# A change to a kernel

A Trainium2 kernel in raw Bass. Each change is traced through the code before it is run; then its result is given, and at the end why.

## The inputs

From the reference program:

~~~python
D_MODEL = 1024
BATCH = 1
SEQ = 256
DEPTH = 1
ATT_Q_HEADS = 8
ATT_KV_HEADS = 2
ATT_HEAD_DIM = 64
WINDOW = 128
ATT_BLOCK = 128
GLA_HEADS = 4
GLA_DK = 64
GLA_DV = 128
GLA_GATE_RANK = 16
GLA_GATE_NORMALIZER = 16.0
GLA_CHUNK = 64
N_EXPERTS = 32
TOP_K = 4
D_EXPERT = 1024
SWIGLU_LIMIT = 7.0
SWIGLU_ALPHA = 1.702
MOE_BLOCK = 128
NORM_EPS = 1e-6
ATT_WIDTH = ATT_Q_HEADS * ATT_HEAD_DIM
ATT_KV_WIDTH = ATT_KV_HEADS * ATT_HEAD_DIM
GLA_K_WIDTH = GLA_HEADS * GLA_DK
GLA_V_WIDTH = GLA_HEADS * GLA_DV
MIX_WIDTH = ATT_WIDTH + GLA_V_WIDTH
IN_SPLITS = (ATT_WIDTH, ATT_KV_WIDTH, ATT_KV_WIDTH, GLA_K_WIDTH, GLA_K_WIDTH, GLA_V_WIDTH, GLA_V_WIDTH, GLA_GATE_RANK)
IN_WIDTH = 2 * ATT_WIDTH + 2 * ATT_KV_WIDTH + 2 * GLA_K_WIDTH + 2 * GLA_V_WIDTH + GLA_GATE_RANK - ATT_WIDTH
HEAD_DIM = 64
NSA_HEADS = 4
NSA_W = NSA_HEADS * HEAD_DIM
NSA_CMP_LEN = 32
NSA_CMP_STRIDE = 16
NSA_CMP_HIDDEN = 256
NSA_SEL_BLOCK = 64
NSA_TOPN = 16
NSA_WINDOW = 512
MOBA_HEADS = 4
BIG = 1e9
def setup_inputs(seed=0):
    out = dict(first_inputs(seed))
    for name, value in second_inputs(seed + 1).items():
        if name != "x":
            out[name + "_2"] = value
    for name, value in third_inputs(seed + 2).items():
        if name != "x":
            out[name + "_3"] = value
    return out
def setup_inputs(seed=0):
    import zlib
    import numpy as np
    out = dict(_drawn_inputs(seed))
    spreads = {}
    factors = {'g_post_mix': 2.821,
     'g_post_ffn': 5.619,
     'sinks': 3.042,
     'b_mlp1': 4.62,
     'b_mlp2': 5.574,
     'c_3': 8.0,
     'w_ada_3': 8.0,
     'b_ada_3': 8.0,
     'norm1_3': 8.0,
     'norm2_3': 8.0,
     'w_in_3': 8.0,
     'w_ret_o_3': 8.0,
     'q_norm_3': 8.0,
     'kv_norm_3': 8.0,
     'w_uq_3': 8.0,
     'w_ukv_3': 8.0,
     'w_mla_o_3': 8.0,
     'w_out_3': 8.0,
     'w_grp_3': 8.0,
     'b_grp_3': 64.0,
     'w_exp_3': 8.0,
     'b_exp_3': 64.0,
     'w1_3': 8.0,
     'w3_3': 8.0,
     'w2_3': 8.0,
     'final_norm_3': 7.933}
    for name, (base, spread) in spreads.items():
        noise = np.random.default_rng([zlib.crc32(name.encode()), seed]).standard_normal(out[name].shape)
        drawn = base * np.exp(spread * noise) if base else spread * noise
        out[name] = __import__('jax').numpy.asarray(drawn.astype(out[name].dtype))
    for name, factor in factors.items():
        out[name] = (out[name] * factor).astype(out[name].dtype)
    return out
~~~

## The kernel

This version passes the check below. Parts that the changes do not touch are left out, as marked.

~~~python
from contextlib import ExitStack
import numpy as np
import concourse.bass as bass
from concourse import mybir
F32 = mybir.dt.float32
ALU = mybir.AluOpType
ACT = mybir.ActivationFunctionType
AX = mybir.AxisListType
P = 128
S = 256
NT = S // P
D = 1024
KT = D // P
E1, F1 = 32, 1024
TOP1 = 4
E3, F3, G3, PG3 = 32, 256, 4, 8
# ... lines 17 to 20 left out
SLOTS = 3
EARLY = 2
SLAB = 4096
BANK = 512
# ... lines 25 to 30 left out
C3 = 32
JOBS = 4
QUADS = E3 // JOBS
PASSES3 = QUADS + TOP3 * S // C3
SLOTS3 = JOBS * C3
# ... lines 36 to 120 left out
def build(nc, I, out, rel_scratch):
    first, end, first_slab, release = product_plan()
    landed = landed_plan()
    with ExitStack() as ctx:
# ... lines 125 to 129 left out
        X = sb("X", [P, NT, D])
        H = sb("H", [P, NT, D])
        HTY = sb("HTY", [P, SLAB])
        HT = HTY[:, 0:KT * S].rearrange("p (k s) -> p k s", k=KT)
        Y = HTY[:, KT * S:].rearrange("p (a d) -> p a d", a=NT)
        MOD = sb("MOD", [P, 6, D])
        spare = sb("spare", [P, GVSLOTS * D + 12 * S])
        GV = spare[:, 0:GVSLOTS * D].rearrange("p (v d) -> p v d", v=GVSLOTS)
        BD = spare[:, GVSLOTS * D:GVSLOTS * D + 8 * S].rearrange("p (g h s) -> p g h s", g=4, h=2)
        QL = spare[:, GVSLOTS * D + 8 * S:].rearrange("p (l c i) -> p l c i", l=len(WIDE), c=2)
# ... lines 140 to 152 left out
        wr1 = sb("wr1", [P, KT, E1])
        wr3 = sb("wr3", [P, KT, G3 + E3])
# ... lines 155 to 159 left out
        ps = ctx.enter_context(nc.psum_tensor("ps", [P, 8, BANK], F32))
        def shaped(v, shape):
            names = "abcd"[:len(shape)]
            if len(shape) == 1:
                return v
            return v.rearrange(f"p ({' '.join(names)}) -> p {' '.join(names)}",
                               **{k: s for k, s in zip(names, shape)})
        def carve(base, *shape):
            n = int(np.prod(shape))
            assert base + n <= 13312, (base, shape)
            return shaped(scr[:, base:base + n], shape)
        def borrow(base, *shape):
            n = int(np.prod(shape))
            assert D <= base and base + n <= GVSLOTS * D + 12 * S, (base, shape)
            return shaped(spare[:, base:base + n], shape)
# ... lines 175 to 179 left out
        cvec = shaped(cols[:, 0:16], (2, KT))
# ... lines 181 to 183 left out
        cmp_pe = shaped(cols[:, 32:64], (2, 16))
        csil = shaped(cols[:, 64:80], (2, KT))
# ... lines 186 to 189 left out
        att_stat = [{n: stat[:, 144 + 32 * b + 4 * i:148 + 32 * b + 4 * i]
                     for i, n in enumerate(("max", "shift", "sum", "inv", "sink"))} for b in range(2)]
# ... lines 192 to 208 left out
        m1 = {n: sem("m1_" + n) for n in (
            "counted", "listed", "masked", "pick", "pick_back", "gather", "slots_read", "turn_tokens", "gather_read", "back", "back_read",
            "up", "up_read", "glu", "sig", "hidden", "turn", "turn_read", "gates_turned", "gates_read", "down_read",
# ... lines 212 to 214 left out
        early_landed = slab_landed[SLOTS:]
        m1_landed = [sem(f"m1_landed{i}") for i in range(6)]
        m1_row_landed = sem("m1_row_landed")
        m3 = {n: sem("m3_" + n) for n in (
            "counted", "listed", "masked", "pick", "pick_back", "gather", "gather_read", "sil", "hidden", "turn",
            "turn_read", "down", "down_read", "back", "back_read", "sum", "step")}
        m3_landed = [sem(f"m3_landed{i}") for i in range(6)]
        m3_half_used = [sem(f"m3_half_used{h}") for h in range(2)]
# ... lines 223 to 236 left out
        ada_bias = [scr[0:6 * D // P, col:col + P] for col in (6144, 5120, 8192)]
# ... lines 238 to 240 left out
        places = [ring[:, i, :] for i in range(SLOTS)] + [scr[:, 9216:9216 + SLAB], MOD[:, 2:6, :].rearrange("p m d -> p (m d)")]
# ... lines 242 to 245 left out
        XG, XS, GPT = carve(0, KT, C1), carve(256, S), carve(512, S)
# ... lines 247 to 262 left out
        m1_slabs = [shaped(ring[:, j, :], (2, 2 * F1)) for j in range(3)] + [
            MOD[:, 1:5, :].rearrange("p (k m) d -> p k (m d)", k=2), shaped(HTY[:, :], (4, D)), carve(9216, 4, D)]
        flat_h = H.rearrange("p a d -> p (a d)")
        KL, KN = shaped(flat_h[:, 0:D], (len(WIDE), 2, P)), shaped(flat_h[:, D:2 * D], (len(NARROW), 2, S))
        LD = shaped(HTY[:, 0:8 * S], (2, PART, S))
        AT = shaped(flat_h[:, D:2 * D], (4, S)), shaped(HTY[:, D:D + 4 * P], (4, P))
        NP = shaped(HTY[:, 0:D], (len(NARROW) * NT, 4, P // 2))
        QB, KB, INCL = carve(10496, 2, S), shaped(HTY[:, D + 4 * P:2 * D], (2, S)), carve(11008, P).bitcast(mybir.dt.int32)
        NB = shaped(HTY[:, 0:D], (2, NT, 2, P))
# ... lines 272 to 290 left out
        RV, RG = carve(4096, NT, D), carve(6144, NT, D)
# ... lines 292 to 295 left out
        MG1, MG2 = carve(0, NT, D), MOD[:, 0:2, :]
        QNT, QPE, KNT, VV = carve(0, 8, S), carve(2048, 2, 4, S), carve(4096, 8, S), carve(9472, NT, D)
        YM = carve(0, NT, D)
        def borrow3(base, *shape):
            return borrow(GVSLOTS * D + base, *shape)
        LR, LE = borrow3(0, NT, 36), borrow3(72, NT, 36)
        GE, MASK3 = borrow3(144, NT, E3), borrow3(208, NT, E3)
        LOGITS3, CHOSEN3 = borrow3(272, NT, 49), borrow3(370, NT, 49)
        INGROUP, BEST3 = borrow3(468, NT, 38), borrow3(544, NT, 38)
        TOPG, TOPE = borrow3(620, NT, 8), borrow3(636, NT, 8)
        GSEL, GPEN = borrow3(652, NT, G3), borrow3(660, NT, G3)
        MASKED3 = borrow3(668, 3 * E3)
        EPLACE3 = borrow3(764, NT, E3)
        QCOUNT, QSTEPS, QMORE = borrow3(828, QUADS), borrow3(836, S // C3), borrow3(844, QUADS, S // C3)
        PASSED, START3 = borrow3(908, PASSES3 + 2, QUADS), borrow3(1116, PASSES3 + 2)
        OFFSET3, WORK3 = borrow3(1142, PASSES3 + 2), borrow3(1168, WORK_COLUMNS - COUNT3)
        rcur3, gcur3 = borrow3(1203, NT, JOBS), borrow3(1211, NT, JOBS)
        PICK3, PICKG3 = borrow3(1280, NT, SLOTS3), borrow3(1536, NT, SLOTS3)
        PT3, hT3 = borrow3(1792, S), borrow3(2048, 2, SLOTS3)
        sil3, aS3 = borrow3(2304, F3), borrow3(2560, F3)
# ... lines 316 to 323 stand in the diff
        for t in range(NT):
            for grp in range(2):
                unit("window", t, grp, P * (t + 1), 64)
        for t in range(NT):
            for kind in ("cmp", "sel", "win", "moba"):
                unit(kind, t, 0, NCMP if kind == "cmp" else P * (t + 1), 64)
        for t in range(NT):
            for grp in range(2):
                unit("mla", t, grp, P * (t + 1), P)
        n_window, n_nsa = 4, 8
        def bias_of(u, pair):
            kind, t, grp, nk, _ = units[u]
            if kind == "cmp":
                return BIASC[:, t, 2 * pair:2 * pair + 2, :]
            k0 = S - nk
            if kind in ("sel", "win", "moba"):
                h = (4 if kind == "moba" else 0) + 2 * pair
                return BIAS[:, h:h + 2, k0:S]
            m = window if kind == "window" else causal
            return m[:, k0:S].unsqueeze(1).to_broadcast([P, 2, nk])
# ... lines 344 to 371 left out
        def slot(s, k, n, off=0):
            return shaped(places[place(s)][:, off:off + k * n], (k, n))
# ... lines 374 to 376 left out
        def _(sp):
            at = [0]
            def slab():
                s = at[0]
                at[0] += 1
                if s >= SLOTS + EARLY:
                    sp.wait_ge(product_ready, release[s - SLOTS - (EARLY if s < 2 * SLOTS + EARLY else 0)])
                return s
            def load(s, dst, src):
                sp.dma_start(dst, src).then_inc(slab_landed[place(s)], 16)
            def column_slabs(w, bounds, view=kpn):
                for lo, hi in zip(bounds, bounds[1:]):
                    s = slab()
                    load(s, slot(s, KT, hi - lo), view(w[:, lo:hi]))
            with nc.allow_non_contiguous_dma("short vectors"):
                for dst, src in ((cvec[:, 0, :], I["c"][0].rearrange("(p k) -> p k", k=KT)),
                                 (cvec[:, 1, :], I["c_3"][0].rearrange("(p k) -> p k", k=KT)),
                                 (ada_bias[0], I["b_ada"][0].rearrange("(n c) -> n c", c=P)), (ident[:, :], I["c_ident"])):
                    sp.dma_start(dst, src).then_inc(first_landed, 16)
            sp.dma_start(X[:, :, :], I["x"][0].rearrange("(a p) n -> p a n", p=P)).then_inc(x_landed, 16)
            def ada_view(ap):
                return ap.rearrange("(p k) n -> p k n", k=KT)
            wide = list(range(0, 6 * D + 1, BANK))
# ... lines 400 to 404 left out
            def choice(position):
                return sp.value_load(work[0:1, bass.ds(position + ORDER, 1)], min_val=0, max_val=E1 - 1)
            def expert_slab(e, j, dst=None):
                if j < 4:
                    src = I["w_mlp1"][0][e][2 * P * j:2 * P * (j + 1), :].rearrange("(p k) n -> p k n", p=P)
                    sp.dma_start(m1_slabs[j] if dst is None else dst, src).then_inc(m1_landed[j], 16)
                else:
                    sp.dma_start(m1_slabs[j].rearrange("p (t k) n -> p t k n", t=2),
                                 I["w_mlp2"][0][e][BANK * (j - 4):BANK * (j - 3), :].rearrange("(t p k) n -> p t k n", t=2, p=P))\
                        .then_inc(m1_landed[j], 16)
            def expert_row(e):
                sp.dma_start(b1row[0:P:32, :], I["b_mlp1"][0][bass.ds(e, 1), :].rearrange("e (c n) -> (e c) n", c=4))\
                    .then_inc(m1_row_landed, 16)
            def next_expert(e, begin):
                through = sp.value_load(work[0:1, bass.ds(e + (THROUGH - 1), 1)], min_val=1, max_val=PASSES)
                own = choice(e)
                for j in (2, 3):
                    sp.wait_ge(m1_slab_used[j], through)
                    expert_slab(own, j)
                sp.wait_ge(m1["up"], through)
                expert_row(own)
                for j in (4, 5):
                    sp.wait_ge(m1_slab_used[j], through)
                    expert_slab(own, j)
                if begin:
                    behind = choice(e + 1)
                    for j in range(2):
                        sp.wait_ge(moved[j], e + 1)
                        expert_slab(behind, j, m1_arrivals[j])
            sp.wait_ge(mix_ready, 1)
# ... lines 435 to 437 left out
            sp.wait_ge(product_ready, end["out1"])
            for j in range(2):
                sp.dma_start(m1_slabs[j], I["w_mlp1"][0][0][2 * P * j:2 * P * (j + 1), :].rearrange("(p k) n -> p k n", p=P)).then_inc(early_landed[j], 16)
            expert_slab(0, 2)
            sp.wait_ge(h2_ready, NT)
            expert_slab(0, 3)
            expert_row(0)
            sp.wait_ge(product_ready, end["route1"])
            expert_slab(0, 4)
            sp.wait_ge(m1["counted"], 1)
            with sp.Fori(1, E1 - 1) as e:
                next_expert(e, True)
            next_expert(E1 - 1, False)
            n_passes = sp.value_load(work[0:1, 0:1], min_val=E1, max_val=PASSES)
            sp.wait_ge(m1["up"], n_passes)
# ... lines 453 to 467 left out
            load(s, slot(s, KT, 320), kpn(w3[:, 4480:4800]))
            for half in range(2):
                load(s, slot(s, KT, 64, 2560)[:, :, 32 * half:32 * half + 32],
                     kpn(w3[:, 4736 + 32 * (1 - half):4768 + 32 * (1 - half)]))
            column_slabs(w3, [4800, 5312, 5824, 6336, 6848])
            column_slabs(I["w_ret_o_3"][0], [0, 512, 1024])
            for grp in range(2):
                s = slab()
                load(s, slot(s, 3, 768), kpn(I["w_uq_3"][0][:, 768 * grp:768 * (grp + 1)]))
                pe_cols = kpn(I["w_uq_3"][0]).rearrange("p k (h c) -> p k h c", h=8)
                for half in range(2):
                    dst = shaped(places[place(s)][:, 2304:3072], (3, 4, 64))[:, :, :, 32 * half:32 * half + 32]
                    c = P + 32 * (1 - half)
                    for k in range(3):
                        load(s, dst[:, k], pe_cols[:, k, 4 * grp:4 * grp + 4, c:c + 32])
            s = slab()
            load(s, slot(s, 2, 2048), kpn(I["w_ukv_3"][0]))
            column_slabs(I["w_mla_o_3"][0], [0, 512, 1024])
            column_slabs(I["w_out_3"][0], [0, 512, 1024])
            w1 = I["w1_3"][0].rearrange("g e d f -> (g e) d f")
            w3e = I["w3_3"][0].rearrange("g e d f -> (g e) d f")
            w2 = I["w2_3"][0].rearrange("g e f d -> (g e) f d")
# ... lines 490 to 502 stand in the diff
                    expert_slab(q, j, m3_arrivals[j])
            def next_quad(q, begin, arrivals_first=False):
                through = sp.value_load(work[0:1, bass.ds(q + (THROUGH3 - 1), 1)], min_val=1, max_val=PASSES3)
                sp.wait_ge(m3_half_used[1], through)
                for j in (2, 3):
                    expert_slab(q, j)
                if arrivals_first:
                    arrivals(q + 1)
                sp.wait_ge(m3["down"], through)
                for j in (4, 5):
                    expert_slab(q, j)
                if begin and not arrivals_first:
                    arrivals(q + 1)
            sp.wait_ge(merge_ready, NT)
            for j in range(2):
                expert_slab(0, j, landed=early_landed[j])
            expert_slab(0, 2)
            sp.wait_ge(product_ready, end["out3"])
            for j in (3, 4, 5):
                expert_slab(0, j)
            sp.wait_ge(u2_ready, NT)
            expert_slab(1, 0, m3_arrivals[0])
            sp.wait_ge(product_ready, end["route3"])
            expert_slab(1, 1, m3_arrivals[1])
            sp.wait_ge(m3["counted"], 1)
            next_quad(1, True, arrivals_first=True)
            with sp.Fori(2, QUADS - 1) as q:
                next_quad(q, True)
            next_quad(QUADS - 1, False)
            for a in range(NT):
                sp.wait_ge(final_ready, a + 1)
                sp.dma_start(out[0][P * a:P * (a + 1), :], H[:, a, :]).then_inc(stored, 16)
            sp.wait_ge(stored, 16 * NT)
        @block.gpsimd
        def _(pool):
            n = [0]
            def const(dst, src, landed=consts_landed):
                n[0] += 1
                pool.dma_start(dst, src).then_inc(landed, 16)
# ... lines 542 to 549 left out
            with nc.allow_non_contiguous_dma("short vectors"):
# ... lines 551 to 554 left out
                for i, (area, value) in enumerate(((tab[32:33, :], 1.0), (ones[:, :], 1.0), (BD[:, :, :, :], 0.0),
# ... lines 556 to 558 left out
                pool.wait_ge(slab_landed[place(first_slab["in1"])], landed[first_slab["in1"]])
# ... lines 560 to 590 left out
            pool.dma_start(BIASR, bass.AP(rs.tensor, 0, [[1, P], [BANK, 8], [1, S]])).then_inc(rel_landed, 16)
            with nc.allow_non_contiguous_dma("every sixteenth distance"):
                for t in range(NT):
                    for h in range(4):
                        pool.dma_start(BIASCR[:, t, h, :], bass.AP(rs.tensor, 159 - P * t + BANK * h, [[1, P], [16, NCMP]]))\
# ... lines 596 to 604 left out
            for j in range(2):
                pool.wait_ge(early_landed[j], 16 + 16)
                pool.sem_inc(moved[j], 1)
            pool.wait_ge(m1["counted"], 1)
            with pool.Fori(1, E1) as e:
                through = pool.value_load(work[0:1, bass.ds(e + (THROUGH - 1), 1)], min_val=1, max_val=PASSES)
                for j in range(2):
                    pool.wait_ge(m1_landed[j], 16 * e)
                    pool.wait_ge(m1_slab_used[j], through)
                    pool.sem_inc(moving, 1)
                    pool.tensor_copy(m1_slabs[j], m1_arrivals[j]).then_inc(moved[j], 1)
            pool.wait_ge(m1["sum"], 1)
            pool.dma_start(cw2, I["nsa_cmp_w2_2"][0].rearrange("a (c p) n -> p a c n", p=P)).then_inc(block2_params_landed, 16)
            pool.dma_start(pww, kpn(I["conv_pw_w_2"][0])).then_inc(block2_params_landed, 16)
            pool.dma_start(convrow, I["conv_dw_w_2"][0]).then_inc(block2_params_landed, 16)
            for kv in range(2):
                pool.dma_start(cmp_b1[kv], I["nsa_cmp_b1_2"][0][kv:kv + 1, :]).then_inc(block2_params_landed, 16)
            pool.dma_start(ada_bias[1], I["b_ada_3"][0].rearrange("(n c) -> n c", c=P)).then_inc(block2_params_landed, 16)
            for area in (BD, KN):
                pool.memset(area, 0.0).then_inc(zeros_again, 1)
            for v in range(4, 8):
                vector(v)
            pool.wait_ge(mix_ready, 2)
            pool.dma_start(ada_bias[2], I["b_ada_3"][0].rearrange("(n c) -> n c", c=P)).then_inc(tables_landed, 16)
            pool.dma_start(decay, I["c_decay"].rearrange("p (h s) -> p h s", h=4)).then_inc(tables_landed, 16)
            pool.dma_start(ropes, I["c_ropes"].rearrange("p (h s) -> p h s", h=4)).then_inc(tables_landed, 16)
# ... lines 631 to 643 stand in the diff
        @block.tensor
        def _(pe):
            done = [0]
            def bank():
                if done[0] >= PBANKS:
                    pe.wait_ge(product_free, done[0] - PBANKS + 1)
                return ps[:, done[0] % PBANKS, :]
            def close(mm):
                mm.then_inc(product_ready, 1)
                done[0] += 1
            def weights(s):
                pe.wait_ge(slab_landed[place(s)], landed[s])
            def mm_k(o, lhs, rhs, nk, begin=True, end=True):
                for k in range(nk):
                    mm = pe.matmul(o, lhs(k), rhs(k), start=begin and k == 0, stop=end and k == nk - 1)
                return mm
            def turn(src, ready=None, tiles=range(NT)):
                for a in tiles:
                    if ready is not None:
# ... lines 663 to 669 left out
            def tokens(rhs, width, lhs=HT, nk=KT, tiles=range(NT)):
                if width * NT <= BANK:
                    b = bank()
                    for a in range(NT):
                        mm = mm_k(b[:, a * width:(a + 1) * width], lambda k: lhs[:, k, P * a:P * (a + 1)], rhs, nk)
                    close(mm)
                else:
                    for a in tiles:
                        b = bank()
                        close(mm_k(b[:, 0:width], lambda k: lhs[:, k, P * a:P * (a + 1)], rhs, nk))
            def features(cols_of, rhs=HT, nk=KT, m=P):
                b = bank()
                for i, c in enumerate(cols_of):
                    if isinstance(c, tuple):
# ... lines 684 to 687 left out
                    else:
                        mm = mm_k(b[0:m, S * i:S * (i + 1)], c, lambda k: rhs[:, k, :], nk)
# ... lines 690 to 694 left out
            def wide_stage(name, lhs=HT, width=BANK):
                n_slabs = next(len(per_slab) for stage, per_slab, _ in STAGES if stage == name)
                for i in range(n_slabs):
                    s = first_slab[name] + i
                    weights(s)
                    w = slot(s, KT, BANK)
                    tokens(lambda k: w[:, k, :], BANK, lhs)
            def wide_by_tile(name, lhs=HT):
# ... lines 703 to 705 left out
                for a in range(NT):
                    for i in range(2):
                        w = slot(s + i, KT, BANK)
# ... lines 709 to 712 left out
            def mod_parts(s, j, i, bias=None):
                weights(s)
                w = slot(s, KT, BANK)
                b = bank()
                for k in range(KT):
# ... lines 718 to 848 left out
            turn(H, h1_ready)
# ... lines 850 to 852 left out
            w = slot(s, KT, BANK)
# ... lines 854 to 856 left out
            w = slot(s + 1, KT, BANK)
# ... lines 858 to 861 left out
            w2 = slot(s + 2, KT, BANK)
            features([col(w2, 0), col(w2, P)])
            tokens(lambda k: w2[:, k, S:2 * S], S)
            weights(s + 3)
            w3 = slot(s + 3, KT, BANK)
# ... lines 867 to 869 left out
            w4 = slot(s + 4, KT, 272)
# ... lines 871 to 917 left out
            turn(H, h2_ready)
# ... lines 919 to 943 left out
            def gather(n):
                pe.wait_ge(m1["pick"], n + 1)
                if not (isinstance(n, int) and n == 0):
                    pe.wait_ge(m1["gather_read"], n)
                for a in range(NT):
                    for q in range(STRIPS1):
                        mm = pe.matmul(ps[C1 * q:C1 * (q + 1), 3, 0:S], PICK[:, a, :], H[:, a, S * q:S * (q + 1)],
# ... lines 951 to 963 left out
            def up(n, e):
                if not (isinstance(n, int) and n == 0):
# ... lines 966 to 982 left out
            def turn_hidden(n):
                pe.wait_ge(m1["hidden"], n + 1)
                pe.wait_ge(m1["back_read"], n + 1)
# ... lines 986 to 1009 left out
            def expert_of(n):
                return pe.value_load(work[0:1, bass.ds(n + OF_PASS, 1)], min_val=0, max_val=E1 - 1)
            def expert_pass(n, e):
                pe.wait_ge(m1["gather_read"], n + 1)
                up(n, e)
                if isinstance(n, int):
# ... lines 1016 to 1045 left out
            w = slot(s, KT, BANK)
# ... lines 1047 to 1051 left out
            w1 = slot(s + 1, KT, 396)
            features([twice(w1, 0)])
            tokens(lambda k: w1[:, k, 64:140], 76)
            features([col(w1, 140), col(w1, 268)])
            for i in range(4):
                weights(s + 2 + i)
                wi = slot(s + 2 + i, KT, BANK)
# ... lines 1059 to 1087 left out
            for half in range(2):
                mm = mm_k(b[64 * half:64 * half + 64, 0:NCMP], lambda k: cw2[:, 0, k, :], lambda k: CHID[:, 0, k, :], 2)
            close(mm)
            b = bank()
            close(mm_k(b[0:NCMP, 0:64], lambda k: CHID[:, 1, k, :], lambda k: cw2[:, 1, k, :], 2))
# ... lines 1093 to 1132 left out
            for i in range(8):
                s = first_slab["ff1"] + i
                weights(s)
                w = slot(s, KT, BANK)
# ... lines 1137 to 1146 left out
            turn(H, u1_ready)
            pe.wait_ge(product_free, end["u1T"])
            s = first_slab["in3"]
            for i in range(9):
                weights(s + i)
                w = slot(s + i, KT, BANK if i < 8 else 384)
# ... lines 1153 to 1158 left out
            w = slot(s + 9, KT, 320)
            wx = slot(s + 9, KT, 64, 2560)
# ... lines 1161 to 1173 left out
            for h in range(4):
                if h >= 2:
                    pe.wait_ge(ret_decayed, h - 1)
                for kt in range(NT):
                    o = ps[:, 4 + h % 2, 0:S] if kt == 0 else ps[:, 4 + h % 2, S:S + P]
                    mm = mm_k(o, lambda c: RK[:, 2 * h + c, P * kt:P * (kt + 1)], lambda c: RQ[:, 2 * h + c, P * kt:S], 2)
# ... lines 1180 to 1200 left out
            for grp in range(2):
# ... lines 1202 to 1204 left out
                wx = shaped(places[place(s)][:, 2304:3072], (3, 4, 64))
# ... lines 1206 to 1223 left out
            turn(H, merge_ready)
            pe.wait_ge(product_free, end["mergeT"])
            wide_by_tile("out3")
            turn(H, u2_ready)
            pe.wait_ge(product_free, end["u2T"])
            tokens(lambda k: wr3[:, k, :], G3 + E3)
            pe.wait_ge(product_free, end["route3"])
            for a in range(NT):
                for half in range(2):
                    pe.matmul(sum_bank(a, half), ident[:, :], X[:, a, BANK * half:BANK * (half + 1)], start=True, stop=False,
                              skip_group_check=True)
            pe.wait_ge(m3["masked"], 1)
            b = bank()
            for a in range(NT):
                pe.matmul(b[:, E3 * a:E3 * (a + 1)], tri[:, :], MASK3[:, a, :], start=True, stop=a == 0)
                if a == 1:
                    pe.matmul(b[:, E3:2 * E3], ones[:, 0:P], MASK3[:, 0, :], start=False, stop=True)
            for a in range(NT):
                mm = pe.matmul(b[:, 2 * E3:3 * E3], ones[:, 0:P], MASK3[:, a, :], start=a == 0, stop=a == 1)
            close(mm)
            def gather(n):
                pe.wait_ge(m3["pick"], n + 1)
                if not (isinstance(n, int) and n <= 1):
# ... lines 1247 to 1253 stand in the diff
                if h == 0:
                    pe.wait_ge(m3["gather_read"], 2 * n + 2)
                for j in (2 * h, 2 * h + 1):
# ... lines 1257 to 1268 stand in the diff
                pe.wait_ge(m3["down_read"], n + 1)
                for a in range(NT):
                    for half in range(2):
                        mm = pe.matmul(sum_bank(a, half), PT3[:, P * a:P * (a + 1)], YS3[:, BANK * half:BANK * (half + 1)],
                                       start=False, stop=last, skip_group_check=True)
                    if last:
                        mm.then_inc(m3["sum"], 1)
            def turn_hidden(n):
                pe.wait_ge(m3["hidden"], n + 1)
                for c in range(2):
                    mm = pe.transpose(ps[:, 1, P * c:P * (c + 1)], aS3[:, c:F3:2], ident[:, :])
                mm.then_inc(m3["turn"], 1)
            def back(n):
                pe.wait_ge(m3["pick_back"], n + 1)
                pe.wait_ge(m3["turn_read"], n + 1)
                for a in range(NT):
                    mm = pe.transpose(ps[:, 1, S + P * a:S + P * (a + 1)], PICKG3[:, a, :], ident[:, :])
# ... lines 1286 to 1297 stand in the diff
                if first:
                    up(n, q, 1)
                    gather(n + 1)
                else:
                    gather(n + 1)
                    up(n, q, 1)
                    scatter(n - 1)
                turn_hidden(n)
                back(n)
                down(n, q)
            gather(0)
            quad_pass(0, 0, first=True)
            pe.wait_ge(m3["listed"], 1)
            n_passes = pe.value_load(work[0:1, COUNT3:COUNT3 + 1], min_val=QUADS, max_val=PASSES3)
            with pe.Fori(1, n_passes) as n:
                quad_pass(n, pe.value_load(work[0:1, bass.ds(n + QUAD_OF, 1)], min_val=0, max_val=QUADS - 1))
            scatter(n_passes - 1, last=True)
        @block.scalar
        def _(act):
            done = [0]
# ... lines 1318 to 1328 left out
            def read(dst, src, func=ACT.Copy, **kw):
                act.activation(dst, src, func, **kw).then_inc(product_free, 1)
# ... lines 1331 to 1341 left out
            def wide(dst, func=ACT.Copy):
                for i in range(2):
                    for a in range(NT):
                        b = product()
                        read(dst[:, a, BANK * i:BANK * (i + 1)], b, func)
            def wide_by_tile(dst, roots_of_tile):
                for a in range(NT):
                    for i in range(2):
                        b = product()
                        read(dst[:, a, BANK * i:BANK * (i + 1)], b)
# ... lines 1352 to 1357 left out
            def modulation(j, i):
                read(ada_quarters[j], product()[:, 0:P])
                read(MOD.rearrange("p m d -> p (m d)")[:, BANK * i:BANK * (i + 1)], product())
# ... lines 1361 to 1402 left out
            def linear_outputs(dst, dv):
                for a in range(NT):
                    read(dst[:, a, :], product()[:, 0:4 * dv])
            def log_sigmoid_part(dst, src):
                step(act.activation(dst, src, ACT.Abs))
                step(act.activation(dst, dst, ACT.Exp, scale=-1.0))
                act.activation(dst, dst, ACT.Ln, bias=1.0).then_inc(loglog_ready, 1)
# ... lines 1410 to 1412 left out
            for x in range(5):
                if x < 4:
                    read(ada_halves[x % 2], product()[:, 0:P])
                if x >= 1:
                    i = first_gains[x - 1]
                    read(MOD.rearrange("p m d -> p (m d)")[:, BANK * i:BANK * (i + 1)], product())
# ... lines 1419 to 1467 left out
            wide_by_tile(H, 2)
# ... lines 1469 to 1476 left out
            def gathered(n):
                if not (isinstance(n, int) and n == 0):
# ... lines 1479 to 1482 left out
            def way_back(n):
                act.wait_ge(m1["back"], n + 1)
                act.activation(GPT, ps[:, 2, S:2 * S], ACT.Copy).then_inc(m1["back_read"], 1)
# ... lines 1486 to 1564 left out
            def mod_row(i):
                read(MOD.rearrange("p m d -> p (m d)")[:, BANK * i:BANK * (i + 1)], product())
# ... lines 1567 to 1576 left out
            for a in range(NT):
                for i in range(2):
                    read(H[:, a, BANK * i:BANK * (i + 1)], product())
# ... lines 1580 to 1590 left out
            for i in range(8):
                read(H[:, :, P * i:P * (i + 1)], two(product(), P))
# ... lines 1593 to 1618 left out
            wide(H)
# ... lines 1620 to 1626 left out
                for j in range(2):
                    read(QPE[:, j, 2 * grp:2 * grp + 2, :], two(product()))
            for j in range(4):
                read(KNT[:, 2 * j:2 * j + 2, :], two(product()))
            wide(VV)
            attention(n_window + n_nsa, len(units))
            turned()
            wide_by_tile(YM, 0)
            turned()
            wide_by_tile(H, 1)
            turned()
            read(LR[:, :, :], two(product(), G3 + E3))
            act.wait_ge(route_shift, 2)
            act.activation(LE[:, :, :], LE[:, :, :], ACT.Exp).then_inc(route_exp, 1)
            read(MASKED3[:, :], product()[:, 0:3 * E3])
            def gathered(n):
                if not (isinstance(n, int) and n == 0):
                    act.wait_ge(m3_half_used[1], n)
                for half in range(2):
                    act.wait_ge(m3["gather"], 2 * n + half + 1)
# ... lines 1647 to 1653 stand in the diff
                act.activation(hT3[:, :, :], two(ps[:, 1, :], P), ACT.Copy).then_inc(m3["turn_read"], 1)
            def way_back(n):
                act.wait_ge(m3["back"], n + 1)
                act.activation(PT3, ps[:, 1, S:2 * S], ACT.Copy).then_inc(m3["back_read"], 1)
            def quad_pass(n):
                gate(n)
                turned_hidden(n)
                gathered(n + 1)
                way_back(n)
            gathered(0)
            quad_pass(0)
            act.wait_ge(m3["listed"], 1)
            n_passes = act.value_load(work[0:1, COUNT3:COUNT3 + 1], min_val=QUADS, max_val=PASSES3)
            with act.Fori(1, n_passes) as n:
                quad_pass(n)
            for a in range(NT):
                act.wait_ge(m3["sum"], a + 1)
                step(act.activation(Y[:, a, :].rearrange("p (c n) -> p c n", c=2), ps[:, 4 + 2 * a:6 + 2 * a, :], ACT.Square,
                                    scale=1.0 / 32.0, accum_out=var[:, a:a + 1]))
                act.activation(std[:, a:a + 1], var[:, a:a + 1], ACT.Sqrt, bias=small_eps).then_inc(out_root, 1)
        @block.vector
        def _(dve):
# ... lines 1676 to 1682 left out
            def tell(ins, signal, value):
                ins.then_inc(signal, 1)
                dve.wait_ge(signal, value)
# ... lines 1686 to 1710 left out
            def gain_scale(scale):
                m = MOD[:, scale, :]
                vector_done(dve.scalar_tensor_tensor(m, m, 1.0, vector(), ALU.add, ALU.mult))
            def gain_gate(gate):
                vector_done(dve.tensor_tensor(MOD[:, gate, :], MOD[:, gate, :], vector(), ALU.mult))
            def rms_modulate_tile(src, shift, scale, ready, a):
                moments(src[:, a, :], a)
                inverse_roots(1, 1e-6, square=True, first=a)
                step(dve.scalar_tensor_tensor(H[:, a, :], src[:, a, :], rstd[:, a:a + 1], MOD[:, scale, :], ALU.mult, ALU.mult))
                tell(dve.tensor_tensor(H[:, a, :], H[:, a, :], MOD[:, shift, :], ALU.add), ready, a + 1)
            def add_gated_norm_tile(src, gate, a):
                moments(src[:, a, :], a)
                inverse_roots(1, 1e-6, square=True, first=a)
                step(dve.scalar_tensor_tensor(src[:, a, :], src[:, a, :], rstd[:, a:a + 1], MOD[:, gate, :], ALU.mult, ALU.mult))
                step(dve.tensor_tensor(X[:, a, :], X[:, a, :], src[:, a, :], ALU.add))
            def add_gated_tile(src, gate, a):
                step(dve.tensor_tensor(src[:, a, :], src[:, a, :], MOD[:, gate, :], ALU.mult))
                step(dve.tensor_tensor(X[:, a, :], X[:, a, :], src[:, a, :], ALU.add))
            def add_gated_norm(src, gate, semaphore, value):
# ... lines 1730 to 1733 left out
                for a in range(NT):
                    step(dve.scalar_tensor_tensor(src[:, a, :], src[:, a, :], rstd[:, a:a + 1], MOD[:, gate, :], ALU.mult, ALU.mult))
                    step(dve.tensor_tensor(X[:, a, :], X[:, a, :], src[:, a, :], ALU.add))
            def center_scale(dst, src, i):
                step(dve.tensor_scalar(dst, src, moment[:, 2 * i:2 * i + 1], rstd[:, i:i + 1], ALU.subtract, ALU.mult))
# ... lines 1739 to 1770 left out
            def finish(u):
# ... lines 1772 to 1785 left out
                dst = Y[:, t, at:at + 4 * width].rearrange("p (h d) -> p h d", h=4)
                add = kind in ("sel", "win")
                tell(dve.tensor_tensor(ONSA if add else dst, o, st["inv"].unsqueeze(2).to_broadcast([P, 4, width]), ALU.mult),
                     att["out_read"], u + 1)
                if add:
                    step(dve.tensor_tensor(dst, dst, ONSA, ALU.add))
# ... lines 1792 to 1798 left out
            def spans(n, cum):
                for i, m in enumerate(LEVELS_OF[n]):
# ... lines 1801 to 1805 left out
            def weigh_spans(n, q, k):
                dve.wait_ge(lin["span_exp"], n + 1)
                for i, m in enumerate(LEVELS_OF[n]):
# ... lines 1809 to 1831 left out
            def merge(n, products):
                dve.wait_ge(product_free, products)
                tmp = lin_tiles[n]["tmp"]
                for tile in range(NT):
# ... lines 1836 to 1843 left out
                    for i, m in enumerate(NARROW):
# ... lines 1845 to 1882 left out
            for a in range(NT):
                step(dve.scalar_tensor_tensor(H[:, a, :], X[:, a, :], rstd[:, a:a + 1], MOD[:, 1, :], ALU.mult, ALU.mult))
            dve.wait_ge(product_free, end["ada1a"])
            for a in range(NT):
                tell(dve.tensor_tensor(H[:, a, :], H[:, a, :], MOD[:, 0, :], ALU.add), h1_ready, a + 1)
# ... lines 1888 to 1917 left out
            for a in range(NT):
                dve.wait_ge(product_free, end["out1"] - 2 * (NT - 1 - a))
                add_gated_norm_tile(H, 2, a)
# ... lines 1921 to 1933 left out
            def pick(e, offset, n, astep):
                astep(dve.tensor_copy(gcur.unsqueeze(2), GT[:, :, bass.ds(e, 1)]))
                astep(dve.tensor_scalar(rcur.unsqueeze(2), EPLACE[:, :, bass.ds(e, 1)], offset, None, ALU.subtract))
# ... lines 1937 to 1998 left out
            def activation(n, astep):
# ... lines 2000 to 2004 left out
                tell(dve.scalar_tensor_tensor(aS, lin1, 1.0, sig, ALU.add, ALU.mult), m1["hidden"], n + 1)
# ... lines 2006 to 2009 left out
            def expert_of(n):
                return dve.value_load(work[0:1, n + OF_CHOICE:n + OF_CHOICE + 1] if isinstance(n, int) else work[0:1, bass.ds(n + OF_CHOICE, 1)],
                                      min_val=0, max_val=E1 - 1)
            def expert_pass(n):
# ... lines 2014 to 2019 left out
                if not (isinstance(n, int) and n == 0):
                    dve.wait_ge(m1["back"], n)
                    pick_back(n)
                pick(expert_of(n + 1), OFFSET1[:, n + 1:n + 2] if isinstance(n, int) else OFFSET1[:, bass.ds(n + 1, 1)], n + 1, astep)
# ... lines 2024 to 2087 left out
            add_layer_norm(H, (end["out2"] - 4, end["out2"] - 2), lambda a: dve.sem_inc(y2_ready, 1))
# ... lines 2089 to 2093 left out
            add_layer_norm(H, (end["ff2"], end["ff2"]), lambda a: rms_modulate_tile(X, 0, 1, u1_ready, a))
            dve.wait_ge(tables_landed, 48)
            for i, r in enumerate((RQ, RK)):
# ... lines 2097 to 2138 left out
            tell(dve.tensor_tensor(H[:, :, :], H[:, :, :], MG1[:, :, :], ALU.mult), ret_gated, 1)
# ... lines 2140 to 2146 left out
            for a in range(NT):
                dve.wait_ge(product_free, end["mlao"] - 2 * (NT - 1 - a))
                step(dve.tensor_tensor(YM[:, a, :], YM[:, a, :], MG2[:, a, :], ALU.mult))
                tell(dve.tensor_tensor(H[:, a, :], H[:, a, :], YM[:, a, :], ALU.add), merge_ready, a + 1)
            gain_scale(4)
            for a in range(NT):
                dve.wait_ge(product_free, end["out3"] - 2 * (NT - 1 - a))
                add_gated_tile(H, 2, a)
# ... lines 2155 to 2184 left out
            def pick(first_expert, offset, n, astep):
                astep(dve.tensor_copy(gcur3, GE[:, :, bass.ds(first_expert, JOBS)]))
                astep(dve.tensor_scalar(rcur3, EPLACE3[:, :, bass.ds(first_expert, JOBS)], offset, None, ALU.subtract))
                shape = [P, NT * JOBS, C3]
                tell(dve.tensor_tensor(PICK3.rearrange("p a (t c) -> p (a t) c", t=JOBS), iota[:, 0:C3].unsqueeze(1).to_broadcast(shape),
                                       rcur3.rearrange("p a t -> p (a t)").unsqueeze(2).to_broadcast(shape), ALU.is_equal),
                     m3["pick"], n + 1)
            def pick_back(n):
                shape = [P, NT * JOBS, C3]
                tell(dve.tensor_tensor(PICKG3.rearrange("p a (t c) -> p (a t) c", t=JOBS), PICK3.rearrange("p a (t c) -> p (a t) c", t=JOBS),
                                       gcur3.rearrange("p a t -> p (a t)").unsqueeze(2).to_broadcast(shape), ALU.mult),
                     m3["pick_back"], n + 1)
            shape = [P, NT * JOBS, C3]
            step(dve.tensor_copy(rcur3, EPLACE3[:, :, 0:JOBS]))
            tell(dve.tensor_tensor(PICK3.rearrange("p a (t c) -> p (a t) c", t=JOBS), iota[:, 0:C3].unsqueeze(1).to_broadcast(shape),
                                   rcur3.rearrange("p a t -> p (a t)").unsqueeze(2).to_broadcast(shape), ALU.is_equal), m3["pick"], 1)
            through3 = WORK3[:, 1:1 + QUADS]
            step(dve.tensor_reduce(QCOUNT, count.rearrange("p (q t) -> p q t", t=JOBS), AX.X, ALU.max))
            step(dve.tensor_scalar(QSTEPS, iota[:, 0:S // C3], float(C3), None, ALU.mult))
            step(dve.tensor_tensor(QMORE, QCOUNT.unsqueeze(2).to_broadcast([P, QUADS, S // C3]),
                                   QSTEPS.unsqueeze(1).to_broadcast([P, QUADS, S // C3]), ALU.is_gt))
# ... lines 2206 to 2220 left out
            step(dve.tensor_scalar(OFFSET3, OFFSET3, float(C3), None, ALU.mult))
            dve.wait_ge(route_exp, 2)
            GSUM = moment[:, 0:8]
            step(dve.tensor_tensor(GE, LE[:, :, G3:], MASK3, ALU.mult))
            step(dve.tensor_reduce(GSUM[:, 0:NT], LE[:, :, 0:G3], AX.X, ALU.add))
            step(dve.tensor_reduce(GSUM[:, NT:2 * NT], GE, AX.X, ALU.add))
            step(dve.tensor_tensor(GSUM[:, 2 * NT:3 * NT], GSUM[:, 0:NT], GSUM[:, NT:2 * NT], ALU.mult))
            step(dve.reciprocal(GSUM[:, 3 * NT:4 * NT], GSUM[:, 2 * NT:3 * NT]))
            step(dve.tensor_tensor(GE, GE, GSUM[:, 3 * NT:4 * NT].unsqueeze(2).to_broadcast([P, NT, E3]), ALU.mult))
            step(dve.tensor_copy(gcur3, GE[:, :, 0:JOBS]))
            pick_back(0)
            def quad_of(n):
                return dve.value_load(work[0:1, n + QUAD_OF:n + QUAD_OF + 1] if isinstance(n, int) else work[0:1, bass.ds(n + QUAD_OF, 1)],
                                      min_val=0, max_val=QUADS - 1)
            dve.wait_ge(m3["gather"], 2)
            pick(JOBS * quad_of(1), OFFSET3[:, 1:2], 1, step)
            def quad_pass(n):
                own = [0]
                def astep(ins):
                    own[0] += 1
# ... lines 2241 to 2246 stand in the diff
                pick(JOBS * quad_of(n + 2), OFFSET3[:, n + 2:n + 3] if isinstance(n, int) else OFFSET3[:, bass.ds(n + 2, 1)],
                     n + 2, astep)
                dve.wait_ge(m3["down"], n + 1)
                tell(dve.tensor_tensor(YS3, ps[:, 2:4, :].rearrange("p b n -> p (b n)"), MOD[:, 5, :], ALU.mult), m3["down_read"], n + 1)
                assert own[0] == QUAD_STEPS, own[0]
            quad_pass(0)
            n_passes = dve.value_load(work[0:1, COUNT3:COUNT3 + 1], min_val=QUADS, max_val=PASSES3)
            with dve.Fori(1, n_passes) as n:
                quad_pass(n)
            g = vector()
            for a in range(NT):
                dve.wait_ge(out_root, a + 1)
                step(dve.reciprocal(rstd[:, a:a + 1], std[:, a:a + 1]))
                tell(dve.scalar_tensor_tensor(H[:, a, :], ps[:, 4 + 2 * a:6 + 2 * a, :].rearrange("p b n -> p (b n)"), rstd[:, a:a + 1], g,
                                              ALU.mult, ALU.mult), final_ready, a + 1)
OUT_SHAPE = (1, S, D)
def kernel(**inputs):
    import concourse.bacc as _bacc
    from concourse.bass_utils import run_bass_kernel_spmd as _run
    nc = _bacc.Bacc("TRN2", target_bir_lowering=False, num_devices=1)
# ... lines 2267 to 2276 left out
~~~

## The check

Each version is built for the chip and then run in the instruction-level simulator with its race detector on. The run must end, and the outputs must be finite and agree with the reference within bounds. A version can fail by a data race, a semaphore race, a deadlock, NaN or inf, wrong values, a read of memory that it has not written, or a refusal by the build. The simulator fills memory that was never written with NaN and refuses most reads of bytes that still belong to an earlier tile.

## Change 1, to the kernel above

~~~diff
--- before.py
+++ after.py
@@ -316,8 +316,8 @@
         flat_bias = BIAS.rearrange("p h s -> p (h s)")
         XG3, YS3 = shaped(flat_bias[:, 0:D], (KT, SLOTS3)), flat_bias[:, D:2 * D]
         m3_slabs = [scr[:, 0:SLAB], scr[:, SLAB:2 * SLAB], scr[:, 9216:9216 + SLAB]] + [ring[:, i, :] for i in range(SLOTS)]
-        m3_slabs = [shaped(v, (2, 2, 4, F3)) for v in m3_slabs[0:4]] + [shaped(v, (JOBS, D)) for v in m3_slabs[4:]]
-        m3_arrivals = [shaped(v, (2, 2, 4, F3)) for v in (MOD[:, 1:5, :].rearrange("p m d -> p (m d)"), HTY)]
+        m3_slabs = [shaped(v, (2, KT, F3)) for v in m3_slabs[0:4]] + [shaped(v, (2, 2, D)) for v in m3_slabs[4:]]
+        m3_arrivals = [shaped(v, (2, KT, F3)) for v in (MOD[:, 1:5, :].rearrange("p m d -> p (m d)"), HTY)]
         units = []
         def unit(kind, tile, group, nk, width):
             units.append((kind, tile, group, nk, width))
@@ -490,13 +490,8 @@
             def expert_slab(q, j, dst=None, landed=None):
                 dst = m3_slabs[j] if dst is None else dst
                 landed = m3_landed[j] if landed is None else landed
-                if j < 4:
-                    k0, first_expert = 2 * BANK // 2 * (j // 2), JOBS * q + 2 * (j % 2)
-                    for x, w in enumerate((w1, w3e)):
-                        sp.dma_start(dst[:, :, x], w[bass.ds(first_expert, 2)][:, k0:k0 + BANK, :].rearrange("e (p k) n -> p e k n", p=P))\
-                            .then_inc(landed, 16)
-                else:
-                    sp.dma_start(dst, w2.rearrange("(q e) (p c) n -> c q p e n", e=JOBS, c=2)[j - 4][bass.ds(q, 1)].rearrange("q p e n -> (q p) e n"))                        .then_inc(landed, 16)
+                w, rows_each = ((w1, KT), (w3e, KT), (w2, 2))[j // 2]
+                sp.dma_start(dst, w[bass.ds(JOBS * q + 2 * (j % 2), 2)].rearrange("e (p k) n -> p e k n", k=rows_each)).then_inc(landed, 16)
             def arrivals(q):
                 for j in range(2):
                     sp.wait_ge(moved[j], q + E1)
@@ -631,13 +626,13 @@
             for v in range(8, 11):
                 vector(v)
             for j in range(2):
-                pool.wait_ge(early_landed[j], 32 + 32)
+                pool.wait_ge(early_landed[j], 32 + 16)
                 pool.sem_inc(moved[j], 1)
             pool.wait_ge(m3["counted"], 1)
             with pool.Fori(1, QUADS) as q:
                 through = pool.value_load(work[0:1, bass.ds(q + (THROUGH3 - 1), 1)], min_val=1, max_val=PASSES3)
                 for j in range(2):
-                    pool.wait_ge(m3_landed[j], 32 * q)
+                    pool.wait_ge(m3_landed[j], 16 * q)
                     pool.wait_ge(m3_half_used[0], through)
                     pool.sem_inc(moving, 1)
                     pool.tensor_copy(m3_slabs[j], m3_arrivals[j]).then_inc(moved[j], 1)
@@ -1247,7 +1242,7 @@
                     pe.wait_ge(m3["down_read"], n - 1)
                 for half in range(2):
                     for k in range(4):
-                        mm = mm_k(ps[:, 2 + half, P * k:P * (k + 1)], lambda a: H[:, a, BANK * half + k:BANK * (half + 1):4],
+                        mm = mm_k(ps[:, 2 + half, P * k:P * (k + 1)], lambda a: H[:, a, 4 * half + k:D:KT],
                                   lambda a: PICK3[:, a, :], NT)
                     mm.then_inc(m3["gather"], 1)
             def up(n, q, h):
@@ -1257,12 +1252,11 @@
                     if j < 2:
                         pe.wait_ge(moved[j], q + (1 + E1))
                     else:
-                        pe.wait_ge(m3_landed[j], 32 * q + 32)
-                for i in range(4):
+                        pe.wait_ge(m3_landed[j], 16 * q + 16)
+                for k in range(KT):
                     for t in range(JOBS):
-                        mm = pe.matmul(ps[32 * t:32 * (t + 1), 0, :].rearrange("p (x f) -> p x f", x=2),
-                                       XG3[:, 4 * h + i, C3 * t:C3 * (t + 1)], m3_slabs[2 * h + t // 2][:, t % 2, :, i, :],
-                                       start=h + i == 0, stop=h + i == 4)
+                        mm = pe.matmul(ps[32 * t:32 * (t + 1), 0, F3 * h:F3 * (h + 1)], XG3[:, k, C3 * t:C3 * (t + 1)],
+                                       m3_slabs[2 * h + t // 2][:, t % 2, k, :], start=k == 0, stop=k == KT - 1)
                 mm.then_inc(m3_half_used[h], 1)
             def scatter(n, last=False):
                 pe.wait_ge(m3["back_read"], n + 1)
@@ -1286,12 +1280,13 @@
                 mm.then_inc(m3["back"], 1)
             def down(n, q):
                 pe.wait_ge(m3["gather_read"], 2 * n + 4)
+                for j in (4, 5):
+                    pe.wait_ge(m3_landed[j], 16 * q + 16)
                 for c in range(2):
-                    pe.wait_ge(m3_landed[4 + c], 16 * q + 16)
                     for half in range(2):
                         for t in range(JOBS):
                             mm = pe.matmul(ps[32 * t:32 * (t + 1), 2 + half, :], hT3[:, c, C3 * t:C3 * (t + 1)],
-                                           m3_slabs[4 + c][:, t, BANK * half:BANK * (half + 1)], start=c == 0, stop=c == 1)
+                                           m3_slabs[4 + t // 2][:, t % 2, c, BANK * half:BANK * (half + 1)], start=c == 0, stop=c == 1)
                 mm.then_inc(m3["down"], 1)
             def quad_pass(n, q, first=False):
                 up(n, q, 0)
@@ -1647,7 +1642,7 @@
                     act.activation(XG3[:, 4 * half:4 * half + 4, :], ps[:, 2 + half, :].rearrange("p (k c) -> p k c", k=4),
                                    ACT.Copy).then_inc(m3["gather_read"], 1)
             def gate(n):
-                act.wait_ge(m3_half_used[1], n + 1)
+                act.wait_ge(m3_half_used[0], n + 1)
                 act.activation(sil3, ps[:, 0, 0:F3], ACT.Silu).then_inc(m3["sil"], 1)
             def turned_hidden(n):
                 act.wait_ge(m3["turn"], n + 1)
@@ -2241,6 +2236,7 @@
                     ins.then_inc(m3["step"], 1)
                     dve.wait_ge(m3["step"], QUAD_STEPS * n + own[0])
                 dve.wait_ge(m3["sil"], n + 1)
+                dve.wait_ge(m3_half_used[1], n + 1)
                 tell(dve.tensor_tensor(aS3, ps[:, 0, F3:2 * F3], sil3, ALU.mult), m3["hidden"], n + 1)
                 dve.wait_ge(m3["back"], n + 1)
                 pick_back(n + 1)
~~~

### Trace

1. Hunks in order.
- Slab views: `m3_slabs[0:4]` and `m3_arrivals` become (2, KT, F3); `m3_slabs[4:]` become (2, 2, D). All stay 4096 elements.
- SP `expert_slab`: one DMA per slab. Slabs 0,1 hold w1, slabs 2,3 hold w3e, slabs 4,5 hold w2, two experts each. `m3_landed[j]` and `early_landed[j]` gain 16 per load.
- Pool: waits become `early_landed[j] >= 48` and `m3_landed[j] >= 16 * q`.
- PE `gather`: the lhs columns become `4 * half + k:D:KT`; banks 2, 3.
- PE `up`: landed wait `16 * q + 16`; half h writes `ps[32t:32t+32, 0, F3*h:F3*(h+1)]` over k = 0..7, with `start=k == 0`.
- PE `down`: both landed waits come first; the rhs is indexed `[4 + t // 2][:, t % 2, c, ...]`.
- ACT `gate`: waits on `m3_half_used[0]` instead of `[1]`, then reads bank 0.
- DVE `quad_pass`: adds a wait on `m3_half_used[1]` before reading bank 0.

2. Shapes. F3 = 256, KT = 8, D = 1024: 2·8·256 = 4096 and 2·2·1024 = 4096, both equal to `SLAB`. `MOD[:, 1:5, :]` and `HTY` are 4096 as well. w1 rows are 1024 = 128·8; w2 rows are 256 = 128·2. The highest expert index is at q = 7, j odd: 28 + 2 = 30, two experts, ending at 32. Source runs are contiguous (8 KiB per partition per expert), and no space is added.

3. Does the gather layout match the weights? With `(p k)` and k = 8, weight row d = 8p + k. `XG3[:, 4*half + k, :]` comes from H columns `4*half + k` stepped by 8, so partition p holds d = 8p + (4·half + k): 128 columns each. `up` pairs `XG3[:, k]` with slab `[:, t % 2, k, :]`, the same d. Slab `2h + t // 2` holds experts `4q + 2(t // 2)` onward, so job t meets expert 4q + t. The columns 0:256 get w1 (gate) and 256:512 get w3, as the readers expect.

4. Down layout. `turn_hidden` transposes `aS3[:, c:F3:2]`, so partition p of `hT3[:, c]` is f = 2p + c. The w2 view with k = 2 gives row f = 2p + c at index c. Expert 4q + 2(t // 2) + t % 2 = 4q + t. The values line up.

5. Landing counts. `early_landed[j]`: the old wait was 32 + 32 with two DMAs, so the base is 32; one DMA now gives 48, matching. `m3_landed[0..1]`: quad 0 goes to `early_landed`; quad q ≥ 1 arrivals bring 16q, so q = 1 waits 16, q = 4 waits 64, q = 7 waits 112. `m3_landed[2..5]`: quad 0 gives 16, quad q gives 16q + 16, so 128 at q = 7. Each semaphore has one DMA in flight, since the next load waits on `m3_half_used[1]`, `m3["down"]` or `moved[j]`. These waits are met exactly.

6. Slab reuse. Slabs 0,1 are read only by h = 0 and are overwritten by the Pool copy after `m3_half_used[0] >= through`. Slabs 2,3 are read only by h = 1 and are reloaded after `m3_half_used[1] >= through`. Slabs 4,5 are reloaded after `m3["down"] >= through`. Each increment sits on the last matmul of its group, and the Trainium skill's "TensorE: Matmul & The Clock Gate" states that matmuls complete in program order, so these hold.

7. Are the accumulation groups in bank 0 interleaved? For quadrant t, group h = 0 runs k = 0..7 to its stop before `up(n, q, 1)` issues. The h = 1 `start=True` clears the written-bits of the bank in that quadrant but leaves the data, so columns 0:256 keep their finished sum. The two groups are sequential.

8. `XG3` use: both halves now read all eight k. `up` waits `m3["gather_read"] >= 2n + 2` at h = 0, which covers both copies of `gathered(n)`. The overwrite by `gathered(n + 1)` waits `m3_half_used[1] >= n + 1`, after the last read by h = 1. Ordered both ways.

9. Does the ACT read of bank 0 overlap the PE write of h = 1? Pass 0: PE issues `up(0, 0, 0)`, whose last matmul raises `m3_half_used[0]` to 1. ACT `gate(0)` waits only for that value, then runs `act.activation(sil3, ps[:, 0, 0:F3], ACT.Silu)`, reading bank 0 on all 128 partitions. PE, with `first=True`, goes directly to `up(0, 0, 1)`: its waits are `m3_landed[2] >= 16` and `m3_landed[3] >= 16`, DMA completions only. It then issues 32 matmuls into `ps[32t:32t+32, 0, 256:512]`, covering all four quadrants of bank 0. No printed PE line waits on `m3["sil"]`; the first PE wait that follows the Silu is `m3["hidden"]` in `turn_hidden`, after these matmuls. ACT does not wait on `m3_half_used[1]` until `gathered(1)`, after the Silu.

10. The columns are disjoint, 0:256 against 256:512, but the Trainium skill's "PSUM — Partial Sum Buffer" states that a TensorE write and a ScalarE read on the same bank and quadrant collide whether or not they touch the same bytes, and that guarding must go by bank and quadrant. The old wait on `m3_half_used[1]` placed the Silu after every write to bank 0; it is the wait this change removes. Nothing printed orders the two accesses in either direction, so the conflict stands in pass 0.

11. Later passes: for n = 1, a middle n and the last, PE runs `up(n, q, 0)`, `gather(n + 1)`, `up(n, q, 1)`. `gather(n + 1)` waits `m3["pick"] >= n + 2` and `m3["down_read"] >= n`, both raised by DVE in pass n − 1. Neither follows `gate(n)`. The eight-by-two gather matmuls give the Silu a head start in time, but no semaphore order, so the same unordered pair recurs.

12. DVE read of `ps[:, 0, F3:2*F3]`: it follows `m3["sil"] >= n + 1` and the new `m3_half_used[1] >= n + 1`, so it comes after the ACT read and after all PE writes. The next `up(n + 1, q, 0)` follows `turn_hidden(n)`, which waits `m3["hidden"] >= n + 1`. This access is clean.

13. Deadlock? The new DVE wait needs `up(n, q, 1)`, which needs `gather(n + 1)`, hence `pick(n + 1)` from DVE pass n − 1 (or the `pick(..., 1, step)` before the loop). The old path through `m3["sil"]` already depended on `m3_half_used[1]`. The hoisted waits in `down` need loads gated by `m3["down"]` of earlier passes only. No cycle forms.

14. Weighing. Shapes, indices, counts and slab reuse are consistent, so values would be right apart from bank 0. The one fault is the Silu read of bank 0 left unordered against the h = 1 matmuls in the same bank and quadrants, present in every pass and first met in pass 0. The remaining doubt is whether the detector judges PSUM by bank rather than by byte. The forecast is a failure by a PSUM bank conflict.

Verdict before the run: it fails with a data race (chance of passing: 17 in 100).

### Result

The version failed with a data race.

~~~text
PsumBankConflict: PSUM bank conflict (core 0): Activation READ(ps) and the earlier PE WRITE(ps) both use PSUM bank 0, partitions 0-31, and nothing orders them: the earlier instruction is PE instruction #6788 and engine Activation is only synchronized with PE instructions through #6779.
Prior Instruction I-4958 :  PE Matmult out=[dt.float32@ps_set+256:[[4096, 32], [1, 256]]] in=[dt.float32@scr_set+9728:[[13312, 128], [1, 256]], dt.float32@BIAS_set+256:[[2048, 128], [1, 32]]] start_tensor_calc=False stop_tensor_calc=False tile_size=(128, 32) tile_position=(0, 0) 
Current Instruction I-5996 : ACT Activation wait:S[m3_half_used0]>=1 out=[dt.float32@spare_set+5376:[[6144, 128], [1, 256]]] in=[dt.float32@ps_set:[[4096, 128], [1, 256]], 0, 1, 0] func=ActivationFunctionType.Silu  update:S[m3_sil]++1
~~~

## Trying a fix

Steps 9 to 11 found it. The PE write at `ps` +256 reads `scr` +9728: slab 2, k = 2, t = 0, the ninth h = 1 matmul; #6788 − 9 = #6779 is h = 0's last. PE must wait for `m3["sil"]`, keeping the Silu ahead of half 1.

~~~diff
--- before.py
+++ after.py
@@ -1249,4 +1249,6 @@
                 if h == 0:
                     pe.wait_ge(m3["gather_read"], 2 * n + 2)
+                else:
+                    pe.wait_ge(m3["sil"], n + 1)
                 for j in (2 * h, 2 * h + 1):
                     if j < 2:
~~~

Each half-1 write to bank 0 now follows that pass's Silu, in pass 0 and in the loop. `gate(n)` raises `m3["sil"]` to n + 1 and needs only `m3_half_used[0]`, raised before this wait, and ACT work of pass n − 1, so no cycle forms. DVE still waits for half 1 before its read. The remaining risk is a second fault in the new slab layouts or counts that the first conflict hid. Chance of passing: 89 in 100.

The patched version passed the check.

The run confirms that waiting for `m3["sil"]` before half 1 cures the conflict and the check found no second fault behind it; the patched version was not run on a chip. It gives up overlap of the Silu with the half-1 matmuls; from pass 1 `gather(n + 1)` may still overlap it. "PE must wait" is too strong: returning `gate` to `m3_half_used[1]` would also order the pair, but undo the earlier gate. "Needs only" leaves out that ACT waits for `m3["listed"]` before `gate(1)`; PE waits for the same signal before its own loop, so the new wait closes no cycle there either.

## Why change 1 failed

The Trainium skill's "PSUM — Partial Sum Buffer" gives the rule: a TensorE write and a ScalarE read in one bank and quadrant collide even at disjoint columns. In the original kernel, the wait of `gate` on `m3_half_used[1]` put the Silu after both halves. By that page, a chip on which the two overlap raises `PSUM_COLLISION` (status 1004) and mostly returns wrong data to the reader; not run.

The trace in hindsight. Steps 9 and 10 decided it. One detail is false: step 13 says that `up(n, q, 1)` needs `gather(n + 1)` and, for pass 0, the `pick(..., 1, step)` before the loop, but with `first=True` `up(0, 0, 1)` is issued before `gather(1)` and does not need that pick; the step's conclusion that no cycle forms stands. The result settles step 14's doubt: the detector judges by bank, since columns 0:256 and 256:512 do not overlap. Step 5 inferred the base of 32 for `early_landed` from the old wait, as some earlier loads are left out. The patched version keeps those counts and the layouts of steps 3 and 4, and passed with them. The failing run stopped in pass 0, so it did not show step 11's recurrence in later passes, and that step's "head start in time" was a guess.

To carry over. When a PSUM reader's wait is moved earlier so that it overlaps later matmuls, check the bank and quadrant those matmuls write, not their columns. If they share a bank and quadrant with the reader, order the two accesses, in either direction, or move one to another bank or quadrant. The same holds for any two accesses, reads included, by two different engines among TensorE, ScalarE and VectorE.
